# Forward pass of a residual network with attention, recurrent and MLP sub-layers

A Trainium2 kernel in Tile, and a series of changes to it. Each change is traced through the code, then its result is given.

The residual `x` stays in SBUF as one tile of eight slices, each 128 features by 256 tokens, and `block` runs one sub-layer after another on it. Weights are loaded by DMA into `raw` tiles and cut into pieces of four columns (blocks 128 wide), each held as an F32R high tile `wh` and low tile `wl`; the TensorEngine multiplies them with split activations in three terms and sums in PSUM. Generators such as `in_steps` and `out_steps` give out projection work in small steps, which `fill` sets between the dependent steps of `gdn`, `sb` and `nsa`. Tile derives waits from the tile accesses and gives each tile a slot of its tag at its first write; a slot comes back when the last access to its tile has finished. `issue_after` adds ordering edges on one engine.

## The inputs

The reference program's inputs, by name, type and shape:

~~~text
x: float32 [1, 256, 1024]
mix_norm: float32 [2, 1024]
mlp_norm: float32 [2, 1024]
w_up: float32 [2, 1024, 4096]
w_down: float32 [2, 4096, 1024]
final_norm: float32 [1024]
ev_w_in: float32 [1, 1024, 3600]
ev_qkv_conv: float32 [1, 4, 1536]
ev_a_log: float32 [1, 8]
ev_dt_bias: float32 [1, 8]
ev_o_norm: float32 [1, 64]
ev_sc_conv: float32 [1, 3, 512]
ev_w_out: float32 [1, 1024, 1024]
od_w_in: float32 [1, 1024, 2608]
od_cmp_pos: float32 [1, 32, 64]
od_cmp_k_w1: float32 [1, 2048, 256]
od_cmp_k_w2: float32 [1, 256, 64]
od_cmp_v_w1: float32 [1, 2048, 256]
od_cmp_v_w2: float32 [1, 256, 64]
od_w_out: float32 [1, 1024, 1024]
ffn_norm_2: float32 [2, 2, 1024]
ffn_w_in_2: float32 [2, 2, 1024, 5632]
ffn_w_out_2: float32 [2, 2, 2816, 1024]
mix_norm_2: float32 [2, 1024]
a_w_in_2: float32 [1, 1024, 4096]
a_ln_g_2: float32 [1, 2048]
a_ln_b_2: float32 [1, 2048]
a_w_s_2: float32 [1, 8, 128, 128]
a_b_s_2: float32 [1, 8, 128]
a_w_out_2: float32 [1, 2048, 1024]
kv_norm_2: float32 [1024]
w_kv_2: float32 [1024, 512]
b_w_q_2: float32 [1, 1024, 1024]
b_w_o_2: float32 [1, 1024, 1024]
final_norm_2: float32 [1024]
~~~

## The kernel

This version passes the check below. Parts that the changes do not touch are left out, as marked.

~~~python
import math
from contextlib import ExitStack, nullcontext
import concourse.bass as bass
import concourse.tile as tile
from concourse import mybir
from concourse._compat import with_exitstack
F32 = mybir.dt.float32
F32R = mybir.dt.float32r
BF16 = mybir.dt.bfloat16
I32 = mybir.dt.int32
AF = mybir.ActivationFunctionType
ALU = mybir.AluOpType
AX = mybir.AxisListType
PSUM = bass.MemoryType.PSUM
P = 128
T = 256
WPIECE = 4
WBUFS = 8
FILL = 6
SBF = (3, 2, 2)
NSF = (1, 0)
F0 = 42
F1 = 8
F2 = 4
GX = (5, 4, 5)
D = 1024
KD = D // P
NPAR = 461
WARM = 28
SQ_END = 2
SQ_ACT = (5, 7)
SQ_ADD = {3: 0}
HK = (10, 18, 1, 24)
EPS = 1e-6
LN_EPS = 1e-5
NEG = -1.0e30
MATS = ("triu", "tris", "ntril", "negsb", "negnsa", "bones", "vbd", "perm")
GAINS = ("mix0", "mix1", "mlp0", "mlp1", "final1", "ffn00", "ffn01", "ffn10", "ffn11", "smix0", "smix1", "kv", "final2")
SUBS = (
# ... lines 40 to 50 left out
class Net:
    def __init__(self, ctx, tc, A, out):
        self.ctx, self.tc, self.nc, self.A, self.out = ctx, tc, tc.nc, A, out
        nc = self.nc
        pool = lambda name, bufs, **k: ctx.enter_context(tc.tile_pool(name=name, bufs=bufs, **k))
# ... lines 56 to 61 left out
        self.x = self.cp.tile([P, KD, T], F32, name="x")
        nc.scalar.preload_act_table_set("natural_log_exp_and_others")
        self.gains = self.cp.tile([P, len(GAINS), KD], F32, name="gains")
        nc.scalar.dma_start(self.gains, A["gains"])
        self.par = self.cp.tile([P, NPAR], F32, name="par")
        nc.gpsimd.dma_start(self.par, A["ev_par"])
        self.ident = self.cp.tile([P, P], F32, name="ident")
        self.cm = self.cp.tile([P, len(MATS), P], F32, name="cm")
        raw = self.raw0 = self.wp.tile([P, 16, P], F32, tag="raw", name="raw0", bufs=3)
        load_x = lambda q, j: q.dma_start(self.x[:, j : j + 2, :], A["x"][:, j : j + 2, :])
        load_w = lambda q, c: q.dma_start(raw[:, c : c + WPIECE, :], A["ev_qkv"][0][:, c : c + WPIECE, :])
        for i in range(4):
            load_x((nc.sync, nc.scalar)[i % 2], 2 * i)
# ... lines 75 to 85 left out
        self.ab = [self.cp.tile([P, KD, 16], F32R, name=f"ab{i}") for i in range(2)]
        self.ones = self.cp.tile([P, P], F32, name="ones")
        nc.vector.memset(self.ones, 1.0)
        warm = self.ones.bitcast(BF16)
        ps = self.pm.tile([P, T], F32, tag="m", name="warm_ps")
        for _ in range(WARM):
            nc.tensor.matmul(ps, warm[:, :P], warm, start=True, stop=True)
        for i, m in enumerate(MATS):
            setattr(self, m, self.cm[:, i, :])
        self.nones = self.cp.tile([P, P], F32, name="nones")
# ... lines 96 to 102 left out
    def gain(self, name):
        return self.gains[:, GAINS.index(name), :]
    def uid(self, s):
        self.n += 1
        return f"{s}_{self.n}"
    def wload(self, ap):
# ... lines 109 to 112 left out
        if not lazy:
            raw = self.wp.tile([P, 16, P], F32, tag="raw", name=self.uid("raw"), bufs=3)
# ... lines 115 to 119 left out
        def piece(c):
            m = min(WPIECE, n - c)
            h = self.wp.tile([P, WPIECE, P], F32R, tag="wh", name=self.uid("wh"), bufs=WBUFS)
            l = self.wp.tile([P, WPIECE, P], F32R, tag="wl", name=self.uid("wl"), bufs=WBUFS)
# ... lines 124 to 134 left out
        def get(k, w=1):
            k *= w
            if k // WPIECE == len(hs):
                piece(k)
            sl = (slice(None), slice(k % WPIECE, k % WPIECE + w), slice(None))
            h, l = hs[k // WPIECE][sl], ls[k // WPIECE][sl]
            if w == 1:
                return h[:, 0, :], l[:, 0, :]
            return h.rearrange("p a c -> p (a c)"), l.rearrange("p a c -> p (a c)")
        return get
    def mm(self, *args, **kw):
        self.pe = self.nc.tensor.matmul(*args, **kw)
        return self.pe
    def pinned(self):
        return self.tc.issue_after(self.pe.ins)
    def mm3(self, out, wh, wl, xh, xl, start, stop):
        mm = self.mm
        mm(out, wh, xh, start=start, stop=False)
        mm(out, wh, xl, start=False, stop=False)
        mm(out, wl, xh, start=False, stop=stop)
    def bf16(self, nm):
        b = self.buf([P, P], nm + "b", 1, BF16)
        self.nc.vector.tensor_copy(b, getattr(self, nm))
        return b
    def hid_pair(self):
        if self.hb == 0:
            return self.fslot([P, 2, T], "hidh", F32R), self.fslot([P, 2, T], "hidl", F32R)
        h = self.ap.tile([P, 2, T], F32R, tag="hidh", name=self.uid("hidh"), bufs=self.hb)
        l = self.ap.tile([P, 2, T], F32R, tag="hidl", name=self.uid("hidl"), bufs=self.hb)
        return h, l
    def split(self, h, l, src):
        self.nc.scalar.copy(h, src)
        self.nc.vector.tensor_tensor(l, src, h.bitcast(F32), op=ALU.subtract)
    def tick(self, n=1):
        for _ in range(min(n, len(self.todo))):
            self.todo.pop(0)()
    def in_steps(self, wap, npairs, xg, evac):
        late = []
        for j in range(npairs):
            w = self.wload(wap[j])
            ps = self.pd.tile([P, 2, T], F32, tag="d", name=self.uid("ps"))
            for s in range(2):
                for k in range(KD):
# ... lines 178 to 193 left out
                    yield
    def in_pairs(self, wap, npairs, xg, evac):
        for _ in self.in_steps(wap, npairs, xg, evac):
            pass
    def out_tiles(self, wap, nk, hid, evac, first=0):
        nch = max(1, math.ceil(nk / 16))
        step = nk // nch
        for j in range(first, KD):
            ps = self.pd.tile([P, T], F32, tag="d", name=self.uid("ps"))
# ... lines 203 to 213 left out
            evac(j, ps)
    def mm3_add(self, out, wh, wl, xh, xl, start=False):
        mm = self.mm
        first = mm(out, wh, xh, start=start, stop=True, skip_group_check=True)
        mm(out, wh, xl, start=False, stop=True, skip_group_check=True)
        mm(out, wl, xh, start=False, stop=True, skip_group_check=True)
        return first
    def out_early(self, wap, hid, ks):
        state = []
        for i in range(2):
            w = self.wload(wap[i])
            ps = self.pd.tile([P, 2, T], F32, tag="d", name=self.uid("ps"))
# ... lines 226 to 232 left out
    def out_late(self, wap, state, hid, ks, evac):
        for i, (w, ps) in enumerate(state):
            for s in range(2):
                for k in ks:
                    self.mm3_add(ps[:, s, :], *w(s * KD + k), *hid[k])
        self.out_rest(wap, state, hid, evac)
    def out_rest(self, wap, state, hid, evac):
        for i, (w, ps) in enumerate(state):
            for s in range(2):
                evac(2 * i + s, ps[:, s, :])
        self.out_tiles(wap, KD, hid, evac, first=2 * len(state))
    def out_steps(self, wap, hid, nk, state):
        for i in range(2):
            ps = self.pd.tile([P, 2, T], F32, tag="d", name=self.uid("ps"))
            state.append((self.wload(wap[i]), ps))
        first = {}
        for k in range(nk):
            while min(k + 1, nk - 1) not in hid:
                yield
            for i, (w, ps) in enumerate(state):
                for s in range(2):
                    if k == 0 and s == 0:
# ... lines 255 to 259 left out
    def rsqrt(self, ssq, n, scale, eps, nm):
        nc = self.nc
        v = self.sp.tile([P, 16], F32, tag="rv", name=self.uid("rv"))[:, :n]
        y = self.cp.tile([P, 16], F32, tag=nm, name=self.uid(nm))[:, :n]
        a = self.sp.tile([P, 16], F32, tag="ra", name=self.uid("ra"))[:, :n]
        nc.vector.tensor_scalar(v, ssq, scale, eps, op0=ALU.mult, op1=ALU.add)
        nc.vector.tensor_scalar(y.bitcast(I32), v.bitcast(I32), -0.5, float(0x5F3759DF), op0=ALU.mult, op1=ALU.add)
        for _ in range(3):
            nc.vector.tensor_tensor(a, y, y, op=ALU.mult)
            nc.vector.scalar_tensor_tensor(a, a, -0.5, v, op0=ALU.mult, op1=ALU.mult)
            self.newton = nc.vector.scalar_tensor_tensor(y, a, 1.5, y, op0=ALU.add, op1=ALU.mult)
        return y
    def sumsq_tok(self, acc, n):
        ps = self.pm.tile([P, 2, 2], F32, tag="m", name=self.uid("ssq"))
        for i in range(n):
            for t in range(2):
                self.nc.tensor.matmul(ps[:, i, t : t + 1], acc[:, i, t * P : (t + 1) * P], self.ones[:, 0:1], start=True, stop=True)
        return ps
    def sumsq_sum(self, sqs):
        ps = self.pm.tile([P, 2, 2], F32, tag="m", name=self.uid("ssq"))
        for i, a in enumerate(sqs):
            for t in range(2):
                self.nc.tensor.matmul(ps[:, 0, t : t + 1], a[:, t * P : (t + 1) * P], self.ones[:, 0:1], start=i + t == 0, stop=True, skip_group_check=True)
        return ps
    def bcast(self, rs, nm):
        nc = self.nc
        ps = self.pm.tile([P, T], F32, tag="m", name=self.uid("rb"))
        for t in range(2):
            nc.tensor.matmul(ps[:, t * P : (t + 1) * P], rs[:, t : t + 1].to_broadcast([P, P]), self.ident, start=True, stop=True)
        b = self.cp.tile([P, T], F32, tag=nm, name=self.uid(nm))
        nc.scalar.copy(b, ps)
        return b
    def norm_tile(self, j, gains, final=None, start=False):
        nc = self.nc
        xj = self.x[:, j, :]
        for key in gains:
            gcol = self.gain(key) if final is None else self.gprod
            g = gcol[:, j : j + 1]
            h = self.xp.tile([P, T], F32R, tag="xh", name=self.uid("xh"), bufs=2 * KD)
            l = self.xp.tile([P, T], F32R, tag="xl", name=self.uid("xl"), bufs=2 * KD)
            nc.scalar.activation(h, xj, AF.Copy, scale=g)
            nc.vector.scalar_tensor_tensor(l, xj, g, h.bitcast(F32), op0=ALU.mult, op1=ALU.subtract)
            self.xg.setdefault(key, {})[j] = (h, l)
        n = 1 if final is None else 2
        if start:
            if j % 2 == 0:
                self.sqs.append(self.fslot([P, 2, T], "sq0"))
            sq = self.sqs[-1][:, j % 2, :]
            if j in SQ_ACT:
                nc.scalar.activation(sq, xj, AF.Square)
            else:
                nc.gpsimd.tensor_tensor(sq, xj, xj, op=ALU.mult)
            if j in SQ_ADD:
                b = self.sqs.pop()
                (nc.gpsimd, nc.vector)[SQ_ADD[j]].tensor_tensor(self.sqs[-1], self.sqs[-1], b, op=ALU.add)
            if j < KD - 1:
                return
            for _ in range(SQ_END):
                b = self.sqs.pop()
                nc.vector.tensor_tensor(self.sqs[-1], self.sqs[-1], b, op=ALU.add)
            sqs = [t[:, i, :] for t in self.sqs for i in range(2)]
        elif j == 0:
            self.acc = self.sp.tile([P, 2, T], F32, tag="acc", name=self.uid("acc"), bufs=1)
            sq = self.acc
        else:
            sq = self.sp.tile([P, 2, T], F32, tag="sq", name=self.uid("sq"), bufs=2)
        if not start:
            nc.scalar.activation(sq[:, 0, :], xj, AF.Square)
        if final is not None:
            nc.scalar.activation(sq[:, 1, :], xj, AF.Square, scale=self.gain(final)[:, j : j + 1])
        if start:
            pass
        elif not gains and j == KD - 1:
            sqs = [self.acc[:, 0, :], sq[:, 0, :]]
        elif j > 0:
            eng = nc.vector if j == KD - 1 else nc.gpsimd
            eng.tensor_tensor(self.acc[:, :n, :], self.acc[:, :n, :], sq[:, :n, :], op=ALU.add)
        if not gains:
            nc.scalar.activation(xj, xj, AF.Copy, scale=self.gain("final2")[:, j : j + 1])
        if j < KD - 1:
            return
        st = {}
        if not start and gains:
            sqs, acc = None, self.acc
        def stats():
            ss = self.sumsq_sum(sqs) if sqs else self.sumsq_tok(acc, n)
            if final is None:
                self.rs = self.rsqrt(ss[:, 0, :], 2, 1.0 / D, EPS, "rs")
                return
            s2 = self.sp.tile([P, 2, 2], F32, tag="ss", name=self.uid("ss"))
            nc.vector.tensor_scalar(s2, ss, 1.0 / D, None, op0=ALU.mult)
            nc.vector.tensor_scalar(s2[:, 0, :], s2[:, 0, :], EPS, None, op0=ALU.add)
            nc.vector.scalar_tensor_tensor(s2[:, 1, :], s2[:, 0, :], EPS, s2[:, 1, :], op0=ALU.mult, op1=ALU.add)
            self.rs = self.rsqrt(s2[:, 1, :], 2, 1.0, 0.0, "rs")
            st["r1"] = self.rsqrt(s2[:, 0, :], 2, 1.0, 0.0, "rs1")
        def spread():
            self.rsB = self.bcast(self.rs, "rsB")
        def rescale():
            r1B = self.bcast(st["r1"], "rs1B")
            for i in range(KD):
                nc.vector.scalar_tensor_tensor(self.x[:, i, :], self.x[:, i, :], self.gain(final)[:, i : i + 1], r1B, op0=ALU.mult, op1=ALU.mult)
        self.todo = [stats, spread]
        self.after = [] if final is None else [rescale]
    def residual(self, scale, nxt):
        nc = self.nc
        x = self.x
        def evac(j, ps):
            if scale == 1.0:
                nc.vector.tensor_tensor(x[:, j, :], ps, x[:, j, :], op=ALU.add)
            else:
                nc.vector.scalar_tensor_tensor(x[:, j, :], ps, scale, x[:, j, :], op0=ALU.mult, op1=ALU.add)
            self.norm_tile(j, *nxt)
        return evac
    def rsB2(self):
        return self.rsB[:, None, :].to_broadcast([P, 2, T])
    def mlp(self, i, key, nxt):
        nc = self.nc
        hid = {}
        def evac(j, ps):
            t = self.sp.tile([P, 2, T], F32, tag="ev", name=self.uid("ev"), bufs=3)
            nc.vector.scalar_tensor_tensor(t, ps, 0.0, self.rsB2(), op0=ALU.max, op1=ALU.mult)
            nc.scalar.activation(t, t, AF.Square)
            h, l = self.hid_pair()
            self.split(h, l, t)
            for s in range(2):
                hid[2 * j + s] = (h[:, s, :], l[:, s, :])
        self.in_pairs(self.A[f"w_up{i}"], 16, self.xg[key], evac)
        self.out_tiles(self.A[f"w_down{i}"], 32, hid, self.residual(1.0, nxt))
    def ffn(self, i, s, key, nxt):
        nc = self.nc
        hid = {}
        def evac(j, ps):
            t = self.sp.tile([P, 2, T], F32, tag="ev", name=self.uid("ev"), bufs=3)
# ... lines 393 to 402 left out
    def tok_mm(self, ps, xh, xl, wh, wl, start, stop):
        mm = self.nc.tensor.matmul
        mm(ps, xh, wh, start=start, stop=False)
        mm(ps, xh, wl, start=False, stop=False)
        mm(ps, xl, wh, start=False, stop=stop)
    def tok_chunks(self, waps, xg, evac):
        late = []
        for j, wap in enumerate(waps):
            w = self.wload(wap)
            ps = self.pd.tile([P, 2, T], F32, tag="d", name=self.uid("ps"))
            for t in range(2):
                sl = slice(t * P, (t + 1) * P)
                for k in range(KD):
                    self.tok_mm(ps[:, t, :], xg[k][0][:, sl], xg[k][1][:, sl], *w(k, 2), k == 0, k == KD - 1)
                if t == 0:
                    self.tick()
            late.append((j, ps))
            if not self.todo or j == len(waps) - 1:
                self.tick(9)
                for e in late:
                    evac(*e)
                late = []
    def bank(self, shape, nm):
        return self.pm.tile(shape, F32, tag="m", name=self.uid(nm))
    def buf(self, shape, tag, bufs=2, dt=F32):
        return self.ap.tile(shape, dt, tag=tag, name=self.uid(tag), bufs=bufs)
    def slot(self, shape, nm, dt=F32):
        return self.ap.tile(shape, dt, tag="slot", name=self.uid(nm), bufs=self.gb)
    def fslot(self, shape, nm, dt=F32):
        return self.ap.tile(shape, dt, tag="fslot", name=self.uid(nm), bufs=self.fb)
    def sgu(self, key, nxt):
        nc = self.nc
        A = self.A
# ... lines 436 to 446 left out
        def evac(j, ps):
            for t in range(2):
                vs = v[:, t, j * T : (j + 1) * T]
                nc.scalar.activation(vs, ps[:, t, :], AF.Gelu_apprx_tanh, scale=self.rs[:, t : t + 1])
                nc.vector.bn_stats(stats[:, t, j, :], vs)
# ... lines 452 to 466 left out
        def evac_u(j, ps):
            u = self.sp.tile([P, 2, T], F32, tag="ev", name=self.uid("ev"), bufs=3)
            nc.vector.tensor_tensor(u, ps, self.rsB2(), op=ALU.mult)
            nc.scalar.activation(u, u, AF.Gelu_apprx_tanh)
            us[j] = u
            if j > 0:
                mix(j - 1)
# ... lines 474 to 499 left out
    def kv(self, key):
        nc = self.nc
        self.kT = self.cp.tile([P, 2, T], F32, name="sb_kT")
        self.vt = self.cp.tile([P, 2, T], F32, name="sb_v")
        def evac_k(j, ps):
            nc.vector.tensor_tensor(self.kT, ps, self.rsB2(), op=ALU.mult)
        def evac_v(_, ps):
            for t in range(2):
                nc.scalar.activation(self.vt[:, t, :], ps[:, t, :], AF.Copy, scale=self.rs[:, t : t + 1])
        self.in_pairs(self.A["kv_k"], 1, self.xg[key], evac_k)
        self.tok_chunks([self.A["kv_v"][0]], self.xg[key], evac_v)
    def sb(self, key, nxt):
        nc = self.nc
        A = self.A
# ... lines 514 to 523 left out
        def act(*args, **kw):
            with self.tc.issue_after(table.ins):
                nc.scalar.activation(*args, **kw)
        def evac_q(j, ps):
            q = self.slot([P, 2, T], "qT")
            nc.vector.scalar_tensor_tensor(q, ps, 0.125, self.rsB2(), op0=ALU.mult, op1=ALU.mult)
            qT[len(qT)] = q
        def filler():
            yield from self.in_steps(A["b_q"], 4, self.xg[key], evac_q)
            yield from self.out_steps(A["b_o"], hid, KD, early)
        early = []
        steps = filler()
        def fill(n):
            with self.pinned():
                for _ in range(n):
                    if next(steps, "end") == "end":
                        return
# ... lines 541 to 557 left out
        def weights(n, sps):
            z = zs[n]
            for sx in sps:
                mm(z[:, 0:2, :], ntril, sx[:, 0:2, :], start=False, stop=True, skip_group_check=True)
                mm(z[:, 1, :], nones, sx[:, 2, :], start=False, stop=True, skip_group_check=True)
                mm(z[:, 2, :], ntril, sx[:, 2, :], start=False, stop=True, skip_group_check=True)
            at[n] = self.slot(three, "a")
            act(at[n], z, AF.Exp)
# ... lines 566 to 626 left out
    def gdn(self, key, nxt):
        nc = self.nc
        A = self.A
# ... lines 630 to 640 left out
        silu_after, silus = [], []
        def silu(dst, src):
            if not silu_after:
                silus.append((dst, src))
                return
            with self.tc.issue_after(silu_after[-1].ins):
                nc.scalar.activation(dst, src, AF.Silu)
        def late_silus(inst):
            silu_after.append(inst)
            for a in silus:
                silu(*a)
# ... lines 652 to 671 left out
        def normed(which, co, r, sc):
            pbs = self.head_bcast(r)
            for j in range(2):
                for s in range(2):
                    nc.vector.scalar_tensor_tensor(kq[2 * j + s][:, which, :], co[j][:, s, :], sc, pbs[j][:, s, :], op0=ALU.mult, op1=ALU.mult)
        def evac_k(j, ps):
            ck[j] = conv_pair(ps, 4 + 2 * j, self.slot)
        def evac_q(j, ps):
            cq[j] = conv_pair(ps, 2 * j, self.fslot)
        def evac_v(j, ps):
            vT[j] = conv_pair(ps, 8 + 2 * j, self.fslot)
        def scaled(ps):
            t = self.sp.tile([P, 2, T], F32, tag="ev", name=self.uid("ev"), bufs=3)
            nc.vector.tensor_tensor(t, ps, self.rsB2(), op=ALU.mult)
            return t
# ... lines 687 to 711 left out
        def filler():
            yield from self.in_steps(A["ev_qkv"][2:4], 2, xg, evac_q)
            yield from self.in_steps(A["ev_qkv"][4:6], 2, xg, evac_v)
            yield from self.in_steps(A["ev_fill"], 8, xg, evac_f)
        steps = filler()
        done = [0]
        def fill(n, after=None):
            with self.tc.issue_after(after.ins) if after else nullcontext():
                for _ in range(n):
                    if next(steps, "end") == "end":
                        return
                    done[0] += 1
# ... lines 724 to 761 left out
        def cums():
            pgc = self.bank([P, 4, 8], "pgc")
            mm(pgc[:, 0:2, :], self.triu, g, start=True, stop=True)
            mm(pgc[:, 2:4, :], self.tris, g, start=True, stop=True)
            nc.scalar.copy(gc, pgc)
            nc.scalar.mul(ngc, pgc[:, 0:2, :], -1.0)
# ... lines 768 to 773 left out
        def decay(c, hp):
# ... lines 775 to 782 left out
            self.last_exp = nc.scalar.activation(e, e, AF.Exp, scale=-1.0)
            nc.gpsimd.tensor_tensor(ei, e, triu4, op=ALU.mult)
            nc.vector.tensor_tensor(e, e, beta[:, c, hp::2, None].to_broadcast(four), op=ALU.mult)
            E[c, hp], Ei[c, hp] = e, ei
        egB = self.slot(four, "egB")
        hooks = {HK[0]: cums}
        for i in range(3):
            hooks[HK[1] + HK[2] * i] = lambda i=i: decay(*probs[i])
        for i, _ in enumerate(keys, KD):
            hooks.get(i, lambda: None)()
            if i == HK[3]:
                decay(*probs[3])
# ... lines 795 to 803 left out
        self.hold = hold
        fill(F0)
        self.hold = None
        normed(0, ck, r, 1.0)
        mneg = {}
        m32 = [self.buf([P, 8, 32], f"m32{c}", 1) for c in range(2)]
        for c in range(2):
            pqs = [self.bank(four, "pq") for _ in range(2)]
            for t in range(4):
                for hp, r in enumerate(half):
                    last = mm(pqs[hp][:, t, :], kq[t][r, 0, cur[c]], kq[t][r, 0, cur[c]], start=True, stop=True)
            fill(6, last)
            for hp in range(2):
                m = mneg[c, hp] = E[c, hp]
                nc.vector.scalar_tensor_tensor(m, pqs[hp], -1.0, m, op0=ALU.mult, op1=ALU.mult)
                for q in range(4):
                    rq = slice(32 * q, 32 * q + 32)
                    d = m32[c][rq, 4 * hp : 4 * hp + 4, :]
                    if q % 2:
                        nc.vector.tensor_copy(d, m[rq, :, rq])
                    else:
                        nc.scalar.copy(d, m[rq, :, rq])
        kdec, kbe, kbeT = self.slot(eight, "kdec"), self.slot(eight, "kbe"), self.slot(four, "kbeT")
        vb = [self.slot(eight, "vb") for _ in range(2)]
        def token_side():
            for c in range(2):
                pk = self.bank(eight, "pk")
                for t in range(4):
                    nc.tensor.transpose(pk[:, 2 * t : 2 * t + 2, :], kq[t][:, 0, cur[c]], self.ident)
                d, sc = (kdec, esuf) if c == 0 else (kbe, beg)
                nc.vector.tensor_tensor(d, pk, sc[:, :, None].to_broadcast(eight), op=ALU.mult)
                pv = self.bank(eight, "pv")
                for t in range(4):
                    nc.tensor.transpose(pv[:, 2 * t : 2 * t + 2, :], vT[t // 2][:, t % 2, cur[c]], self.ident)
                nc.vector.tensor_tensor(vb[c], pv, beta[:, c, :, None].to_broadcast(eight), op=ALU.mult)
            pt = self.bank(four, "pkbe")
            for t in range(4):
                nc.tensor.transpose(pt[:, t, :], kbe[:, 2 * t : 2 * t + 2, :], self.ident)
            nc.scalar.copy(kbeT, pt)
        small = [P, 8, 32]
        bl = lambda i: lev[:, i : i + 1, :].to_broadcast(small)
        Dm, DT = {}, {}
        for c in range(2):
            d, dt = self.buf(small, "D", 3), self.buf(small, "DT", 3)
            nc.vector.tensor_tensor(d, m32[c], bl(0), op=ALU.mult)
            nc.vector.tensor_tensor(d, d, bl(5), op=ALU.add)
            nc.vector.transpose(dt.rearrange("p n f -> p (n f)"), d.rearrange("p n f -> p (n f)"))
            Dm[c], DT[c] = d, dt
        quads = [slice(32 * q, 32 * q + 32) for q in range(4)]
        fill(F1, last)
        r = self.head_rsqrt([cq[0], cq[1]], 1.0, EPS)
        fill(F2, self.last_ss)
        for i in range(1, 5):
            xts = {}
            for c in range(2):
                C = self.buf(small, "C", 3)
                nc.gpsimd.tensor_tensor(C, m32[c], bl(i), op=ALU.mult)
                px = self.bank(small, "px")
                for n in range(8):
# ... lines 863 to 865 left out
                nc.scalar.copy(xts[c], px)
            fill(FILL, last)
            for c in range(2):
                pe = self.bank(small, "pe")
# ... lines 870 to 872 left out
                d, dt = self.buf(small, "D", 3), self.buf(small, "DT", 3)
                nc.vector.tensor_tensor(d, pe, Dm[c], op=ALU.add)
                nc.vector.transpose(dt.rearrange("p n f -> p (n f)"), d.rearrange("p n f -> p (n f)"))
                Dm[c], DT[c] = d, dt
            fill(FILL, last)
        D64, T64, W = {}, {}, {}
        for c in range(2):
# ... lines 880 to 891 left out
        for c in range(2):
# ... lines 893 to 900 left out
            nc.vector.tensor_copy(xts[c][64:96, :, :], px[64:96, :, :])
        fill(FILL, last)
        for c in range(2):
            xt, d6, t6 = xts[c], D64[c], T64[c]
# ... lines 905 to 943 left out
        def apply(c, rhs):
            pu = self.bank(eight, "pu")
            for h in range(8):
                n = 4 * (h % 2) + h // 2
                mm(pu[0:64, h, :], T64[c][0:64, n, :], rhs[0:64, h, :], start=True, stop=True)
                mm(pu[64:P, h, :], W[c][:, n, :], rhs[:, h, :], start=True, stop=True)
            u = self.slot(eight, "u")
            nc.scalar.copy(u, pu)
            return u
        v0 = apply(0, vb[0])
        fill(GX[1])
        pS = self.bank([P, 4, 64], "pS")
        for h in range(8):
# ... lines 957 to 959 left out
        r1 = self.slot(eight, "r1")
        fill(3)
        for hp in range(2):
            r = half[hp]
            pY = self.bank([P, 4, 64], "pY")
            for t in range(4):
                mm(pY[:, t, :], kbeT[r, t, :], S1[r, t, :], start=True, stop=True)
            nc.vector.tensor_tensor(r1[:, hp::2, :], vb[1][:, hp::2, :], pY, op=ALU.subtract)
        fill(3)
        v1 = apply(1, r1)
        oT = []
        for tt in range(2):
            po = self.bank([P, 2, T], "po")
            for i in range(2):
# ... lines 974 to 976 left out
                for hp in range(2):
                    r = half[hp]
                    mm(po[r, i, cur[1]], S1[r, t, :], egB[r, t, :], start=True, stop=False)
                for hp in range(2):
                    last = mm(po[half[hp], i, cur[1]], v1[:, 2 * t + hp, :], Ei[1, hp][:, t, :], start=False, stop=True)
            o = self.slot([P, 2, T], "oT")
            nc.scalar.copy(o, po)
            oT.append(o)
        fill(GX[2], last)
        r = self.head_rsqrt(oT, 1.0 / 64, EPS)
        fill(1000)
        self.pool_wl = False
        ys = []
        for tt in range(2):
# ... lines 991 to 1003 left out
    def nsa(self, key, nxt):
        nc = self.nc
        A = self.A
        xg = self.xg[key]
        mm = nc.tensor.matmul
        rope = self.slot([P, 2, T], "rope")
        cmask = self.buf([P, 2, 16], "cmask", 1)
        pos2 = self.buf([P, 16], "pos2", 1)
        w2k = self.buf([P, 2, P], "w2k", 1)
        w2v = self.buf([P, 2, 64], "w2v", 1)
        glr = self.buf([P, KD, 48], "glr", 1)
        for t, nm in ((rope, "rope"), (cmask, "cmask"), (pos2, "od_pos"), (w2k, "od_k_w2"), (w2v, "od_v_w2"), (glr, "od_gl")):
            nc.scalar.dma_start(t, A[nm])
        pair = [P, 2, T]
        qn, qr, vv, xc = {}, {}, {}, {}
        kk = [self.slot(pair, "kk") for _ in range(2)]
        def rotate(dst, src):
            pr = self.bank([P, 2, T], "rot")
            mm(pr, self.perm, src, start=True, stop=True)
            t = self.slot([P, 2, T], "rt")
            nc.vector.tensor_tensor(t, pr, rope[:, 1:2, :].to_broadcast([P, 2, T]), op=ALU.mult)
            u = self.slot([P, 2, T], "ru")
            nc.gpsimd.tensor_tensor(u, src, rope[:, 0:1, :].to_broadcast([P, 2, T]), op=ALU.mult)
            for s, d in enumerate(dst):
                nc.vector.tensor_tensor(d, t[:, s, :], u[:, s, :], op=ALU.add)
        rots = {}
        def evac_in(j, ps):
            if j < 2:
                t = self.sp.tile([P, 2, T], F32, tag="ev", name=self.uid("ev"), bufs=3)
                nc.vector.tensor_tensor(t, ps, self.rsB2(), op=ALU.mult)
                b = [self.slot(pair, "xc") for _ in range(2)]
                for q in range(2):
                    src = t[64 * q : 64 * q + 64, :, :]
                    nc.scalar.dma_start(b[q][0:64, :, :], src)
                    nc.gpsimd.dma_start(b[q][64:P, :, 0 : T - 1], src[:, :, 1:T])
                xc[j] = b
            elif j < 4:
                t = self.sp.tile([P, 2, T], F32, tag="ev", name=self.uid("ev"), bufs=3)
                nc.vector.tensor_tensor(t, ps, self.rsB2(), op=ALU.mult)
                rots[j] = lambda: rotate([kk[s][:, j - 2, :] for s in range(2)], t)
            else:
                q, r = self.slot(pair, "qn"), self.slot(pair, "qr")
                nc.vector.scalar_tensor_tensor(q, ps, 0.125, self.rsB2(), op0=ALU.mult, op1=ALU.mult)
                rots[j] = lambda: rotate([r[:, s, :] for s in range(2)], q)
                for s in range(2):
                    qn[2 * (j - 4) + s], qr[2 * (j - 4) + s] = q[:, s, :], r[:, s, :]
        glh = self.buf([P, KD, 48], "glh", 1, F32R)
        gll = self.buf([P, KD, 48], "gll", 1, F32R)
        self.split(glh, gll, glr)
        kcb = self.buf([P, 2, 32], "kcb", 1)
        nc.vector.memset(kcb, 0.0)
        vcb = self.buf([P, 2, P], "vcb", 1)
        hx = self.buf([P, 2, 2, 4, 2, 16], "hx", 1)
        nc.vector.memset(hx, 0.0)
        hT = self.buf([P, 2, 60], "hT", 1)
# ... lines 1059 to 1061 left out
        def cmp_blocks(i):
            for c in range(2):
                xb = self.slot([P, 8, 4, 15], "xb")
                for q in range(2):
                    win = xc[i][q].rearrange("p g (c r) -> p r g c", r=16)
                    nc.vector.tensor_tensor(
                        xb[:, :, q:4:2, :],
                        win[:, 0:16:2, :, c : c + 15],
                        pos2[:, 8 * c : 8 * c + 8, None, None].to_broadcast([P, 8, 2, 15]),
                        op=ALU.add,
                    )
                xbh = self.slot([P, 8, 60], "xbh", F32R)
# ... lines 1074 to 1076 left out
        def cmp_hidden(i):
            ph = self.bank([60, T], "ph")
            for c in range(2):
                xbh, xbl = blocks[i, c]
                w = self.wload(A["od_w1"][i, c])
                for k in range(8):
                    b = 8 * c + k
                    self.tok_mm(ph, xbh[:, k, :], xbl[:, k, :], *w(k, 2), b == 0, b == 15)
            nc.scalar.activation(hs[i], ph, AF.Silu)
# ... lines 1086 to 1098 left out
        def cmp_keys():
            pk = self.bank([P, 4, 15], "pkc")
            for t in range(2):
                mm(pk, w2k[:, t, :], hT[:, t, :], start=(t == 0), stop=(t == 1))
            nc.vector.tensor_copy(kcb[0:64, :, 0:15], pk[0:64, 0:4:2, :])
            nc.vector.tensor_copy(kcb[64:P, :, 16:31], pk[64:P, 1:4:2, :])
# ... lines 1105 to 1116 left out
        def gate_mm():
            pab["g"] = self.bank([48, T], "pgl")
            for k in range(KD):
                self.mm3(pab["g"], glh[:, k, :], gll[:, k, :], xg[k][0], xg[k][1], k == 0, k == KD - 1)
            gT = self.buf([48, T], "gT", 1)
            nc.vector.tensor_tensor(gT, pab["g"], self.rsB[:48, :], op=ALU.mult)
            return gT
        gate = self.buf([P, 2, 48], "gate", 1)
        def gate_turn(gT):
            ptr = self.bank([P, 2, 48], "pglt")
            for t in range(2):
                nc.tensor.transpose(ptr[:, t, :], gT[:, t * P : (t + 1) * P], self.ident[:48, :48])
            nc.scalar.activation(gate, ptr, AF.Exp, scale=-1.0)
            nc.vector.tensor_scalar(gate, gate, 1.0, None, op0=ALU.add)
            nc.vector.reciprocal(gate, gate)
        hooks = {45: lambda: cmp_blocks(0), 58: lambda: cmp_blocks(1), 64: lambda: cmp_hidden(0), 80: lambda: cmp_hidden(1), 92: lambda: cmp_turn(0), 100: cmp_keys, 108: lambda: cmp_turn(1), 116: cmp_values}
        for i, _ in enumerate(self.in_steps(A["od_in"], 8, xg, evac_in)):
            hooks.get(i + 1, lambda: None)()
            if i > 47 and i % 16 == 5:
                rots[i // 16 - 1]()
        identb, negb = self.bf16("ident"), self.bf16("negnsa")
        def evac_v(i, ps):
            vv[i] = self.slot(pair, "vv")
            for t in range(2):
                nc.scalar.activation(vv[i][:, t, :], ps[:, t, :], AF.Copy, scale=self.rs[:, t : t + 1])
        gT = gate_mm()
        rots[7]()
        sc = self.slot([P, 2, 16, 16], "sc")
        for qt in range(2):
            pc = self.bank([P, 16, 16], "psc")
            for j in range(KD):
                mm(pc[:, 2 * j : 2 * j + 2, :], qn[j][:, qt * P : (qt + 1) * P], kcb[:, j // 4, :], start=True, stop=True)
            nc.vector.tensor_tensor(sc[:, qt, :, :], pc, cmask[:, qt : qt + 1, :].to_broadcast([P, 16, 16]), op=ALU.add)
        gate_turn(gT)
        cmx = self.buf([P, 2, 16], "cmx", 1)
        nc.vector.tensor_reduce(cmx, sc, axis=AX.X, op=ALU.max)
        nc.vector.tensor_scalar(cmx, cmx, -1.0e29, None, op0=ALU.max)
        nc.vector.tensor_tensor(sc, sc, cmx[:, :, :, None].to_broadcast([P, 2, 16, 16]), op=ALU.subtract)
        nc.scalar.activation(sc, sc, AF.Exp)
        cden = self.buf([P, 2, 16], "cden", 1)
        nc.vector.tensor_reduce(cden, sc, axis=AX.X, op=ALU.add)
        nc.vector.tensor_scalar(cden, cden, 0.5, None, op0=ALU.max)
        nc.vector.reciprocal(cden, cden)
# ... lines 1160 to 1166 left out
        def scores(j):
            kt = j // 4
            mx = self.buf([P, 2, 2, 2], "mx", 3)
            den = self.buf([P, 2, 2, 2], "den", 3)
            e = [[self.slot([P, 3 * P], "pex") for _ in range(2)] for _ in range(2)]
            for qt in range(2):
                n = (qt + 1) * P
                ss = [self.bank([P, 2, n], "s") for _ in range(2)]
                for hp in range(2):
                    pmm(ss[hp][:, :, n - P : n], identb, negb[:, None, :].to_broadcast([P, 2, P]), start=True, stop=True)
                for hp in range(2):
                    r = slice(64 * hp, 64 * hp + 64)
                    pmm(ss[hp], qr[j][r, qt * P : (qt + 1) * P], kk[kt][r, :, 0:n], start=False, stop=True, skip_group_check=True)
                for hp in range(2):
                    s = ss[hp]
                    nc.vector.tensor_reduce(mx[:, hp, qt, :], s, axis=AX.X, op=ALU.max, negate=True)
                    for b in range(2):
                        nc.scalar.activation(e[hp][b][:, qs[qt]], s[:, b, :], AF.Exp, bias=mx[:, hp, qt, b : b + 1], accum_out=den[:, hp, qt, b : b + 1])
            nc.vector.reciprocal(den, den)
            nc.vector.tensor_tensor(
                den.rearrange("p h q b -> p q h b"), den.rearrange("p h q b -> p q h b"), g3[:, :, 2 * j : 2 * j + 2, 1:3], op=ALU.mult
            )
            for hp in range(2):
                for b in range(2):
                    for qt in range(2):
                        nc.vector.tensor_scalar(e[hp][b][:, qs[qt]], e[hp][b][:, qs[qt]], den[:, hp, qt, b : b + 1], None, op0=ALU.mult)
            stage[j] = e
        def turn(j, hp, b):
# ... lines 1195 to 1204 left out
        def values(j):
            kt = j // 4
            po = self.bank([P, T], "po")
            u, r4 = kt, 32 * (j % 4)
            pmm(po, vcb[r4 : r4 + 32, u, :], pT[r4 : r4 + 32, u, :], start=True, stop=True)
            for b in range(2):
                for kb in range(2):
                    for hp in range(2):
                        c = slice((2 * kt + hp) * 64, (2 * kt + hp) * 64 + 64)
                        o = po[64 * hp : 64 * hp + 64, kb * P : T]
                        ts = ready[j, hp, b]
                        rhs = ts[:, 0:2, :] if kb == 0 else ts[:, 2, :]
                        pmm(o, vv[b][:, kb, c], rhs, start=False, stop=(b == 1 and kb == 1), skip_group_check=True)
            if j % 2 == 0:
                self.hp = self.hid_pair()
            h, l = self.hp[0][:, j % 2, :], self.hp[1][:, j % 2, :]
            self.split(h, l, po)
            hid[j] = (h, l)
        pmm = self.mm
        steps = self.out_steps(A["od_out"], hid, KD, early)
        def fill(n):
            with self.pinned():
                for _ in range(n):
                    if next(steps, "end") == "end":
                        return
        def pinned(f, *args):
            with self.pinned():
                f(*args)
        scores(0)
        self.tok_chunks([A["od_v"][0]], xg, lambda _, ps: evac_v(0, ps))
        pp = self.bank([P, 2, T], "ppc")
        for u in range(2):
            for qt in range(2):
                nc.tensor.transpose(pp[:, u, qt * P : (qt + 1) * P], sc[:, qt, 8 * u : 8 * u + 8, :], self.ident)
        nc.scalar.copy(pT, pp)
        self.tok_chunks([A["od_v"][1]], xg, lambda _, ps: evac_v(1, ps))
        for j in range(KD):
            if j + 1 < KD:
                pinned(scores, j + 1)
            for i in range(4):
                pinned(turn, j, i // 2, i % 2)
                fill(NSF[0])
            pinned(values, j)
            fill(NSF[1])
        fill(1000)
        self.out_rest(A["od_out"], early, hid, self.residual(1.0, nxt))
    def finish(self):
        nc = self.nc
        self.tick(9)
        for j in range(0, KD, 2):
            xj = self.x[:, j : j + 2, :]
            eng = nc.gpsimd if j == KD - 2 else nc.vector
            eng.tensor_tensor(xj, xj, self.rsB2(), op=ALU.mult)
            (nc.sync, nc.scalar)[j // 2 % 2].dma_start(self.out[:, j : j + 2, :], xj)
    def block(self, name, nxt):
        key = dict(SUBS)[name][-1]
        self.hb, self.gb, self.fb = {"mlp": (16, 1, 1), "ffn": (11, 1, 1), "sgu": (8, 1, 1), "gdn": (0, 18, 12), "nsa": (0, 27, 8), "sb": (0, 28, 8)}[name.rstrip("01")]
        with self.tc.tile_pool(name=name, bufs=1) as self.ap:
# ... lines 1263 to 1267 left out
                self.ffn(int(name[3]), int(name[4]), key, nxt)
            else:
                getattr(self, name)(key, nxt)
@with_exitstack
def kernel_body(ctx: ExitStack, tc: tile.TileContext, A: dict, out: bass.AP, subs=SUBS):
    net = Net(ctx, tc, A, out)
    net.gprod = net.cp.tile([P, KD], F32, name="gprod")
    tc.nc.vector.tensor_tensor(net.gprod, net.gain("final1"), net.gain("ffn00"), op=ALU.mult)
    if subs[0][0] != "gdn":
        for j in range(KD):
            net.norm_tile(j, subs[0][1], start=True)
    for i, (name, _) in enumerate(subs):
        if i + 1 == len(subs):
            nxt = ((), None)
        elif name == "mlp1":
            nxt = (subs[i + 1][1], "final1")
        else:
            nxt = (subs[i + 1][1], None)
        net.block(name, nxt)
    net.finish()
def _host_arrays(I):
    import numpy as np
    c = np.ascontiguousarray
    f32 = np.float32
    def cols(v):
        return c(np.asarray(v).reshape(-1, P).T)
    def pin(w):
        return c(w.reshape(KD, P, w.shape[1] // T, 2, P).transpose(2, 1, 3, 0, 4).reshape(-1, P, 16, P))
    def pout(w):
        a = w.reshape(w.shape[0] // P, P, KD, P).transpose(2, 1, 0, 3)
        if w.shape[0] == D:
            a = a.reshape(4, 2, P, KD, P).transpose(0, 2, 1, 3, 4).reshape(4, P, 16, P)
        return c(a)
    def ptok(w):
        return c(w.reshape(KD, P, w.shape[1] // T, T).transpose(2, 1, 0, 3).reshape(-1, P, 16, P))
    def pglu(w):
        n = w.shape[1] // 2 // P
        return c(w.reshape(KD, P, 2, n, P).transpose(3, 1, 2, 0, 4).reshape(n, P, 16, P))
    I = {k: np.asarray(v) for k, v in I.items()}
    hperm = np.array([8 * t + 4 * hp + i for t in range(2) for i in range(4) for hp in range(2)])
    hcols = (hperm[:, None] * 64 + np.arange(64)[None, :]).reshape(-1)
    A = {}
# ... lines 1310 to 1319 left out
    M = {
# ... lines 1321 to 1356 left out
    par = [
# ... lines 1358 to 1363 left out
        np.tile(I["ev_o_norm"][0], 2)[:, None],
# ... lines 1365 to 1397 left out
def kernel(**inputs):
# ... lines 1399 to 1404 left out
    for name, a in arrays.items():
        aps[name[3:]] = nc.dram_tensor(name, a.shape, mybir.dt.from_np(a.dtype), kind="ExternalInput").ap()
    out = nc.dram_tensor("out_0", (P, KD, T), F32, kind="ExternalOutput").ap()
# ... lines 1408 to 1413 left out
~~~

## The check

Each version is built for the chip and then run in the instruction-level simulator with its race detector on. The run must end, and the outputs must be finite and agree with the reference within bounds. A version can fail by a data race (a PSUM bank conflict among them), a semaphore race, a deadlock, NaN or inf, wrong values, a read of memory that it has not written, or a refusal by the build. The simulator fills memory that was never written with NaN and refuses most reads of bytes that still belong to an earlier tile. Tile gives a tile its slot at its first write; tiles of one tag take their slots in the order in which the code first writes them, while other ready work may be reordered; a deadlock over slots is found when the kernel is built.

## Change 1, to the kernel above

This one passes the check and is taken as given; some later changes start from it.

~~~diff
--- before.py
+++ after.py
@@ -16,13 +16,13 @@
 T = 256
 WPIECE = 4
 WBUFS = 8
-FILL = 6
+FILL = 7
 SBF = (3, 2, 2)
 NSF = (1, 0)
 F0 = 42
 F1 = 8
 F2 = 4
-GX = (5, 4, 5)
+GX = (2, 4, 5)
 D = 1024
 KD = D // P
 NPAR = 461
@@ -317,7 +317,6 @@
             for _ in range(SQ_END):
                 b = self.sqs.pop()
                 nc.vector.tensor_tensor(self.sqs[-1], self.sqs[-1], b, op=ALU.add)
-            sqs = [t[:, i, :] for t in self.sqs for i in range(2)]
         elif j == 0:
             self.acc = self.sp.tile([P, 2, T], F32, tag="acc", name=self.uid("acc"), bufs=1)
             sq = self.acc
@@ -328,7 +327,7 @@
         if final is not None:
             nc.scalar.activation(sq[:, 1, :], xj, AF.Square, scale=self.gain(final)[:, j : j + 1])
         if start:
-            pass
+            sqs = [t[:, i, :] for t in self.sqs for i in range(2)]
         elif not gains and j == KD - 1:
             sqs = [self.acc[:, 0, :], sq[:, 0, :]]
         elif j > 0:
@@ -826,7 +825,7 @@
         kdec, kbe, kbeT = self.slot(eight, "kdec"), self.slot(eight, "kbe"), self.slot(four, "kbeT")
         vb = [self.slot(eight, "vb") for _ in range(2)]
         def token_side():
-            for c in range(2):
+            for c in (1, 0):
                 pk = self.bank(eight, "pk")
                 for t in range(4):
                     nc.tensor.transpose(pk[:, 2 * t : 2 * t + 2, :], kq[t][:, 0, cur[c]], self.ident)
@@ -836,6 +835,7 @@
                 for t in range(4):
                     nc.tensor.transpose(pv[:, 2 * t : 2 * t + 2, :], vT[t // 2][:, t % 2, cur[c]], self.ident)
                 nc.vector.tensor_tensor(vb[c], pv, beta[:, c, :, None].to_broadcast(eight), op=ALU.mult)
+            fill(3)
             pt = self.bank(four, "pkbe")
             for t in range(4):
                 nc.tensor.transpose(pt[:, t, :], kbe[:, 2 * t : 2 * t + 2, :], self.ident)
@@ -1016,7 +1016,7 @@
             nc.scalar.dma_start(t, A[nm])
         pair = [P, 2, T]
         qn, qr, vv, xc = {}, {}, {}, {}
-        kk = [self.slot(pair, "kk") for _ in range(2)]
+        kk = [[self.slot(pair, "kk", F32R) for _ in range(2)] for _ in range(2)]
         def rotate(dst, src):
             pr = self.bank([P, 2, T], "rot")
             mm(pr, self.perm, src, start=True, stop=True)
@@ -1024,8 +1024,10 @@
             nc.vector.tensor_tensor(t, pr, rope[:, 1:2, :].to_broadcast([P, 2, T]), op=ALU.mult)
             u = self.slot([P, 2, T], "ru")
             nc.gpsimd.tensor_tensor(u, src, rope[:, 0:1, :].to_broadcast([P, 2, T]), op=ALU.mult)
-            for s, d in enumerate(dst):
-                nc.vector.tensor_tensor(d, t[:, s, :], u[:, s, :], op=ALU.add)
+            for s, (h, l) in enumerate(dst):
+                nc.vector.tensor_tensor(h, t[:, s, :], u[:, s, :], op=ALU.add)
+                nc.gpsimd.tensor_tensor(t[:, s, :], t[:, s, :], h.bitcast(F32), op=ALU.subtract)
+                nc.gpsimd.tensor_tensor(l, t[:, s, :], u[:, s, :], op=ALU.add)
         rots = {}
         def evac_in(j, ps):
             if j < 2:
@@ -1040,13 +1042,14 @@
             elif j < 4:
                 t = self.sp.tile([P, 2, T], F32, tag="ev", name=self.uid("ev"), bufs=3)
                 nc.vector.tensor_tensor(t, ps, self.rsB2(), op=ALU.mult)
-                rots[j] = lambda: rotate([kk[s][:, j - 2, :] for s in range(2)], t)
+                rots[j] = lambda: rotate([[a[:, j - 2, :] for a in kk[s]] for s in range(2)], t)
             else:
-                q, r = self.slot(pair, "qn"), self.slot(pair, "qr")
+                q = self.slot(pair, "qn")
+                r = [self.slot(pair, "qr", F32R) for _ in range(2)]
                 nc.vector.scalar_tensor_tensor(q, ps, 0.125, self.rsB2(), op0=ALU.mult, op1=ALU.mult)
-                rots[j] = lambda: rotate([r[:, s, :] for s in range(2)], q)
+                rots[j] = lambda: rotate([[a[:, s, :] for a in r] for s in range(2)], q)
                 for s in range(2):
-                    qn[2 * (j - 4) + s], qr[2 * (j - 4) + s] = q[:, s, :], r[:, s, :]
+                    qn[2 * (j - 4) + s], qr[2 * (j - 4) + s] = q[:, s, :], [a[:, s, :] for a in r]
         glh = self.buf([P, KD, 48], "glh", 1, F32R)
         gll = self.buf([P, KD, 48], "gll", 1, F32R)
         self.split(glh, gll, glr)
@@ -1176,7 +1179,8 @@
                     pmm(ss[hp][:, :, n - P : n], identb, negb[:, None, :].to_broadcast([P, 2, P]), start=True, stop=True)
                 for hp in range(2):
                     r = slice(64 * hp, 64 * hp + 64)
-                    pmm(ss[hp], qr[j][r, qt * P : (qt + 1) * P], kk[kt][r, :, 0:n], start=False, stop=True, skip_group_check=True)
+                    for a, b in ((0, 0), (0, 1), (1, 0)):
+                        pmm(ss[hp], qr[j][a][r, qt * P : (qt + 1) * P], kk[kt][b][r, :, 0:n], start=False, stop=True, skip_group_check=True)
                 for hp in range(2):
                     s = ss[hp]
                     nc.vector.tensor_reduce(mx[:, hp, qt, :], s, axis=AX.X, op=ALU.max, negate=True)
@@ -1274,8 +1278,9 @@
     net.gprod = net.cp.tile([P, KD], F32, name="gprod")
     tc.nc.vector.tensor_tensor(net.gprod, net.gain("final1"), net.gain("ffn00"), op=ALU.mult)
     if subs[0][0] != "gdn":
+        net.raw0 = None
         for j in range(KD):
-            net.norm_tile(j, subs[0][1], start=True)
+            net.norm_tile(j, subs[0][1])
     for i, (name, _) in enumerate(subs):
         if i + 1 == len(subs):
             nxt = ((), None)
~~~

## Change 2, on top of change 1

~~~diff
--- before.py
+++ after.py
@@ -22,7 +22,7 @@
 F0 = 42
 F1 = 8
 F2 = 4
-GX = (2, 4, 5)
+GX = (5, 4, 5)
 D = 1024
 KD = D // P
 NPAR = 461
@@ -317,6 +317,7 @@
             for _ in range(SQ_END):
                 b = self.sqs.pop()
                 nc.vector.tensor_tensor(self.sqs[-1], self.sqs[-1], b, op=ALU.add)
+            sqs = [t[:, i, :] for t in self.sqs for i in range(2)]
         elif j == 0:
             self.acc = self.sp.tile([P, 2, T], F32, tag="acc", name=self.uid("acc"), bufs=1)
             sq = self.acc
@@ -327,7 +328,7 @@
         if final is not None:
             nc.scalar.activation(sq[:, 1, :], xj, AF.Square, scale=self.gain(final)[:, j : j + 1])
         if start:
-            sqs = [t[:, i, :] for t in self.sqs for i in range(2)]
+            pass
         elif not gains and j == KD - 1:
             sqs = [self.acc[:, 0, :], sq[:, 0, :]]
         elif j > 0:
@@ -825,7 +826,7 @@
         kdec, kbe, kbeT = self.slot(eight, "kdec"), self.slot(eight, "kbe"), self.slot(four, "kbeT")
         vb = [self.slot(eight, "vb") for _ in range(2)]
         def token_side():
-            for c in (1, 0):
+            for c in range(2):
                 pk = self.bank(eight, "pk")
                 for t in range(4):
                     nc.tensor.transpose(pk[:, 2 * t : 2 * t + 2, :], kq[t][:, 0, cur[c]], self.ident)
~~~

The change sets `GX[0]` back to 5, lets `token_side` take `c` in the order 0, 1 again with `fill(3)` kept, and assigns `sqs` right after the `SQ_END` loop. Two things are to be checked: whether `kdec`, `kbe` and both `vb` tiles get their slots in an order that later readers can release, and whether `sqs` is bound on every path on which `stats` reads it.

With `for c in range(2)` the first writes are `kdec`, `vb[0]`, `kbe`, `vb[1]`, and after `fill(3)` comes `kbeT`. Each of the first four is one `slot` tile, made from a PSUM bank (`pk` or `pv`) and a scalar per token and head. None is computed from another of the four, and nothing in the loop over `c` reads one, so either order of `c` ends with the same four slots taken out of 18. `kbe` is read next: its transposes write `pt`, a PSUM bank, and need no further slot. `kbeT` is then written from `pt`. `vb[0]` is read by `apply(0, vb[0])` and `vb[1]` later by `r1`, so no early reader waits for a later tile of the group.

For `sqs`, a `start` call returns early while `j < KD - 1`. At `j == 7` four tiles have been appended, one was popped at `j == 3`, and the loop pops two; the new line binds the two halves of the remaining tile. Without `start`, `not gains` binds a list, and the other calls set `sqs, acc = None, self.acc`.

`fill` draws on one generator in fixed order, and `fill(1000)` empties it.

Verdict: it passes the check.

Result: the version passed the check.

## Change 3, to the kernel above

~~~diff
--- before.py
+++ after.py
@@ -16,13 +16,13 @@
 T = 256
 WPIECE = 4
 WBUFS = 8
-FILL = 6
+FILL = 7
 SBF = (3, 2, 2)
 NSF = (1, 0)
 F0 = 42
 F1 = 8
 F2 = 4
-GX = (5, 4, 5)
+GX = (2, 4, 5)
 D = 1024
 KD = D // P
 NPAR = 461
@@ -826,7 +826,7 @@
         kdec, kbe, kbeT = self.slot(eight, "kdec"), self.slot(eight, "kbe"), self.slot(four, "kbeT")
         vb = [self.slot(eight, "vb") for _ in range(2)]
         def token_side():
-            for c in range(2):
+            for c in (1, 0):
                 pk = self.bank(eight, "pk")
                 for t in range(4):
                     nc.tensor.transpose(pk[:, 2 * t : 2 * t + 2, :], kq[t][:, 0, cur[c]], self.ident)
@@ -836,6 +836,7 @@
                 for t in range(4):
                     nc.tensor.transpose(pv[:, 2 * t : 2 * t + 2, :], vT[t // 2][:, t % 2, cur[c]], self.ident)
                 nc.vector.tensor_tensor(vb[c], pv, beta[:, c, :, None].to_broadcast(eight), op=ALU.mult)
+            fill(3)
             pt = self.bank(four, "pkbe")
             for t in range(4):
                 nc.tensor.transpose(pt[:, t, :], kbe[:, 2 * t : 2 * t + 2, :], self.ident)
@@ -1237,13 +1238,14 @@
             for qt in range(2):
                 nc.tensor.transpose(pp[:, u, qt * P : (qt + 1) * P], sc[:, qt, 8 * u : 8 * u + 8, :], self.ident)
         nc.scalar.copy(pT, pp)
-        self.tok_chunks([A["od_v"][1]], xg, lambda _, ps: evac_v(1, ps))
         for j in range(KD):
             if j + 1 < KD:
                 pinned(scores, j + 1)
             for i in range(4):
                 pinned(turn, j, i // 2, i % 2)
                 fill(NSF[0])
+            if j == 0:
+                self.tok_chunks([A["od_v"][1]], xg, lambda _, ps: evac_v(1, ps))
             pinned(values, j)
             fill(NSF[1])
         fill(1000)
@@ -1274,8 +1276,9 @@
     net.gprod = net.cp.tile([P, KD], F32, name="gprod")
     tc.nc.vector.tensor_tensor(net.gprod, net.gain("final1"), net.gain("ffn00"), op=ALU.mult)
     if subs[0][0] != "gdn":
+        net.raw0 = None
         for j in range(KD):
-            net.norm_tile(j, subs[0][1], start=True)
+            net.norm_tile(j, subs[0][1])
     for i, (name, _) in enumerate(subs):
         if i + 1 == len(subs):
             nxt = ((), None)
~~~

The change retunes `FILL` and `GX`, swaps the order in `token_side` and adds `fill(3)`, moves the `od_v[1]` `tok_chunks` call to just before `values(0)`, and alters the path for `subs` not starting with `gdn`. Two things are to be checked: whether `vv[1]` and its weight tiles can get slots at the new place, and whether `kbe` is complete before the `pkbe` transposes read it.

The moved `tok_chunks` call now stands behind the four `fill(NSF[0])` calls of `j == 0`, and `NSF[0]` is 1. The first `next(steps, "end")` enters `out_steps`, which loads two weights of 16 columns. `get` adds only the next piece, but `out_steps` takes both `s` halves per `k`, so a weight read as `w(s * KD + k)`, as in `out_late`, needs pieces 0 and 2 at `k == 0`; all four pieces are therefore cut at load. Two weights fill the eight `wh` slots of `WBUFS`.

`vv[1]` is one `slot` tile, written only by `evac_v` after the matmuls on `A["od_v"][1]`. Those need a ninth `wh`. One of the eight is free only after `out_steps` has read columns 0 to 3, thus after `hid[3]`; no matmul of `out_steps` is even traced while `hid[1]` is missing. `values` makes each `hid[j]` and reads `vv[b]` for `b` 0 and 1. So `wh` waits for `hid`, `hid` for `vv[1]`, and `vv[1]` for `wh`.

`kbe` is written at `c == 1`, now first, and `fill(3)` and the transposes follow; Tile orders that read. It cannot help: the build ends in a deadlock over `wh`.

Verdict: it deadlocks.

Result: the version deadlocked.

~~~text
DeadlockException: Deadlock detected!
Tile wh_1094_6388 (needed by I-6390, InstTensorCopy from kernel.py::124) is waiting for a slot of tag 'wh' of pool 'weights' (bufs=8); all of that tag's slots are held by wh_1069_6333, wh_1071_6337, wh_1073_6341, wh_1075_6345, wh_1079_6352, wh_1081_6356, wh_1083_6360, wh_1085_6364.
Tile raw_1282_7267 (needed by I-7268, InstDMACopy from kernel.py::115) is waiting for a slot of tag 'raw' of pool 'weights' (bufs=3); all of that tag's slots are held by raw_1093_6386, raw_1249_7096, raw_1266_7180.
If the tiles on a line above must be live at the same time, raise bufs= for their tag or give some of them another tag.
  line 1411, in kernel: with tile.TileContext(nc) as tc:
~~~

## Change 4, on top of change 1

~~~diff
--- before.py
+++ after.py
@@ -16,7 +16,7 @@
 T = 256
 WPIECE = 4
 WBUFS = 8
-FILL = 7
+FILL = 6
 SBF = (3, 2, 2)
 NSF = (1, 0)
 F0 = 42
@@ -317,6 +317,7 @@
             for _ in range(SQ_END):
                 b = self.sqs.pop()
                 nc.vector.tensor_tensor(self.sqs[-1], self.sqs[-1], b, op=ALU.add)
+            sqs = [t[:, i, :] for t in self.sqs for i in range(2)]
         elif j == 0:
             self.acc = self.sp.tile([P, 2, T], F32, tag="acc", name=self.uid("acc"), bufs=1)
             sq = self.acc
@@ -327,7 +328,7 @@
         if final is not None:
             nc.scalar.activation(sq[:, 1, :], xj, AF.Square, scale=self.gain(final)[:, j : j + 1])
         if start:
-            sqs = [t[:, i, :] for t in self.sqs for i in range(2)]
+            pass
         elif not gains and j == KD - 1:
             sqs = [self.acc[:, 0, :], sq[:, 0, :]]
         elif j > 0:
~~~

The change lowers `FILL` from 7 to 6, so each such call in `gdn` runs one filler step fewer, and assigns `sqs` directly after the `SQ_END` loop instead of in the later `if start:` branch. Two things are to be checked: whether the filler has written `vT[0]` and `vT[1]` before `token_side` transposes them, and whether `sqs` holds the final reduced tiles when `stats` reads it.

The filler runs two `ev_qkv[2:4]` pairs, two `ev_qkv[4:6]` pairs and then `ev_fill`. A pair gives one step per `s` and `k`, 16, so the `v` pairs end with step 64. Every line from the definition of `token_side` to `fill(F2, self.last_ss)` is printed, and none calls it. By then `fill(F0)` with 42, `fill(6, last)` twice, `fill(F1)` with 8 and `fill(F2, ...)` with 4 have drawn 66 steps, none of them counted by `FILL`. Step 65 can be reached only after the `v` generator, whose `late` list is local, has ended, so `vT[0]` and `vT[1]` are set. Tile then orders the transposes after the writes of those tiles. The steps that the smaller `FILL` leaves over are drawn by later `fill` calls, and `fill(1000)` takes the rest before `ys`.

Over the eight `start` calls four `sq0` tiles are appended, at even `j`. One is popped at `j == 3`, and `SQ_END = 2` pops two more, each added into the tile before it. One tile remains when the new line slices its two halves. Nothing later in the call changes `self.sqs`, and `stats` hands both halves to `sumsq_sum`.

Verdict: it passes the check.

Result: the version passed the check.
